# A change to a kernel

A Trainium2 kernel in Tile. Each change is traced through the code before it is run; then its result is given, and at the end why.

## The inputs

From the reference program:

~~~python
D_MODEL = 1024
BATCH = 1
SEQ = 256
DEPTH = 2
GRID_W = 64
CTX_LEN = 256
MIX_WIDTH = 2 * D_MODEL
SSD_WIDTH = D_MODEL
SSD_HEAD_DIM = 64
SSD_HEADS = SSD_WIDTH // SSD_HEAD_DIM
SSD_GROUPS = 2
SSD_HPG = SSD_HEADS // SSD_GROUPS
SSD_STATE = 128
SSD_CHUNK = 128
CONV_K = 3
CONV_CH = SSD_WIDTH + 2 * SSD_GROUPS * SSD_STATE
GLA_HEADS = 4
GLA_V_WIDTH = MIX_WIDTH - SSD_WIDTH
GLA_K_WIDTH = GLA_V_WIDTH // 2
GLA_DK = GLA_K_WIDTH // GLA_HEADS
GLA_DV = GLA_V_WIDTH // GLA_HEADS
GLA_GATE_RANK = 16
GLA_GATE_NORM = 16.0
GLA_CHUNK = 64
D_FF = 4 * D_MODEL
EPS = 1e-6
IN_COLS = (2 * SSD_WIDTH + 2 * SSD_GROUPS * SSD_STATE + 2 * SSD_HEADS
           + 2 * GLA_K_WIDTH + 2 * GLA_V_WIDTH + 2 * GLA_GATE_RANK)
kernel_name = 'hybrid_ssd_gla_prefix_dit_block'
_drawn_inputs = setup_inputs
def setup_inputs(seed: int = 0) -> dict:
    key = jax.random.key(seed)
    ks = jax.random.split(key, 24)
    D = D_MODEL
    f32 = jnp.float32
    def nrm(k, shape, scale):
        return jax.random.normal(k, shape, f32) * scale
    dt0 = jnp.exp(jax.random.uniform(ks[10], (DEPTH, 2, SSD_HEADS), f32)
                  * (math.log(0.1) - math.log(0.001)) + math.log(0.001))
    return {
        'x': nrm(ks[0], (BATCH, SEQ, D), 1.0),
        'c': nrm(ks[1], (BATCH, D), 1.0),
        'ctx': nrm(ks[2], (BATCH, CTX_LEN, D), 1.0),
        'c_ctx': nrm(ks[3], (D,), 1.0),
        'w_ada': nrm(ks[4], (DEPTH, D, 6 * D), 0.5 * D ** -0.5),
        'b_ada': nrm(ks[5], (DEPTH, 6 * D), 0.02),
        'norm1_g': 1.0 + nrm(ks[6], (DEPTH, D), 0.02),
        'w_in': nrm(ks[7], (DEPTH, D, IN_COLS), D ** -0.5),
        'conv_w': nrm(ks[8], (DEPTH, CONV_K, CONV_K, CONV_CH), 1.0 / CONV_K),
        'conv_b': nrm(ks[9], (DEPTH, CONV_CH), 0.02),
        'dt_bias': dt0 + jnp.log(-jnp.expm1(-dt0)),
        'a_log': jnp.log(jax.random.uniform(ks[11], (DEPTH, 2, SSD_HEADS), f32, minval=1.0, maxval=16.0)),
        'd_skip': 1.0 + nrm(ks[12], (DEPTH, 2, SSD_HEADS), 0.02),
        'ssd_norm_g': 1.0 + nrm(ks[13], (DEPTH, SSD_WIDTH), 0.02),
        'gla_w2': nrm(ks[14], (DEPTH, 2, GLA_GATE_RANK, GLA_K_WIDTH), GLA_GATE_RANK ** -0.5),
        'gla_b2': nrm(ks[15], (DEPTH, 2, GLA_K_WIDTH), 0.02),
        'gla_norm_g': 1.0 + nrm(ks[16], (DEPTH, GLA_DV), 0.02),
        'w_out': nrm(ks[17], (DEPTH, MIX_WIDTH, D), MIX_WIDTH ** -0.5),
        'norm2_g': 1.0 + nrm(ks[18], (DEPTH, D), 0.02),
        'w_ff1': nrm(ks[19], (DEPTH, D, D_FF), D ** -0.5),
        'w_ff2': nrm(ks[20], (DEPTH, D_FF, D), D_FF ** -0.5),
        'final_norm_g': 1.0 + nrm(ks[21], (D,), 0.02),
    }
def setup_inputs(seed=0):
    import zlib
    import numpy as np
    out = dict(_drawn_inputs(seed))
    spreads = {}
    factors = {'norm1_g': 4.978,
     'conv_b': 26.261,
     'd_skip': 200.0,
     'ssd_norm_g': 52.018,
     'gla_b2': 8.0,
     'gla_norm_g': 26.95,
     'norm2_g': 12.348,
     'final_norm_g': 20.732}
    for name, (base, spread) in spreads.items():
        noise = np.random.default_rng([zlib.crc32(name.encode()), seed]).standard_normal(out[name].shape)
        drawn = base * np.exp(spread * noise) if base else spread * noise
        out[name] = __import__('jax').numpy.asarray(drawn.astype(out[name].dtype))
    for name, factor in factors.items():
        out[name] = (out[name] * factor).astype(out[name].dtype)
    return out
~~~

## The kernel

This version passes the check below. Parts that the changes do not touch are left out, as marked.

~~~python
from contextlib import ExitStack
import concourse.bass as bass
import concourse.tile as tile
from concourse import mybir
from concourse.masks import make_identity
from concourse._compat import with_exitstack
F32 = mybir.dt.float32
BF16 = mybir.dt.bfloat16
F32R = mybir.dt.float32r
I32 = mybir.dt.int32
AF = mybir.ActivationFunctionType
ALU = mybir.AluOpType
PSUM = bass.MemoryType.PSUM
P = 128
D = 1024
KD = D // P
T = 512
EPS = 1e-6
C_Z, C_X, C_B, C_C, C_DT, C_Q, C_K, C_V, C_R, C_GA = (
    0, 1024, 2048, 2304, 2560, 2592, 3104, 3616, 4640, 5664)
@with_exitstack
def hybrid_kernel(ctx, tc, x, c, ctx_in, c_ctx, w_ada, b_ada, norm1_g, w_in, conv_w, conv_b,
# ... lines 23 to 25 left out
    V, S, G, PE = nc.vector, nc.scalar, nc.gpsimd, nc.tensor
    cp = ctx.enter_context(tc.tile_pool(name="cp", bufs=1))
    wp = ctx.enter_context(tc.tile_pool(name="wp", bufs=3))
    acc = ctx.enter_context(tc.tile_pool(name="acc", bufs=4, space=PSUM))
    spp = ctx.enter_context(tc.tile_pool(name="spp", bufs=4, space=PSUM))
    AHEAD = 700
    uid = [0]
    pool = [None]
    def nm(s):
        uid[0] += 1
        return f"{s}{uid[0]}"
    def spt():
        return spp.tile([P, 512], F32, tag="sp", name=nm("sp"))
    def act_(o, i, f, **kw):
        return S.activation(o, i, f, **kw)
    ident = cp.tile([P, P], F32, name="ident")
    make_identity(nc, ident)
    ones = cp.tile([P, 1], F32, name="ones")
    V.memset(ones, 1.0)
    mle_i = cp.tile([P, P], I32, name="mle_i")
    mge_i = cp.tile([P, P], I32, name="mge_i")
    mle = cp.tile([P, P], F32, name="mle")
    mge = cp.tile([P, P], F32, name="mge")
    for t_, sgn in ((mle_i, 1), (mle, 1), (mge_i, -1), (mge, -1)):
        G.memset(t_, 1)
        G.affine_select(t_, t_, pattern=[[sgn, P]], compare_op=ALU.is_ge, fill=0.0, base=0,
                        channel_multiplier=-sgn)
    m128 = cp.tile([P, 513], BF16, name="m128")
    m64 = cp.tile([P, 513], BF16, name="m64")
    for t_, s_ in ((m128, 128), (m64, 64)):
        V.memset(t_, 1.0)
        V.memset(t_[:, 0:513:s_], 0.0)
    sel = cp.tile([P, 48], F32R, name="sel")
    V.tensor_tensor(sel, ident[:, 0:48], ident[:, 64:112], op=ALU.add)
    comb = cp.tile([P, 2], F32, name="comb")
# ... lines 61 to 63 left out
    hT = cp.tile([P, KD, T], F32, name="hT")
    mods = [cp.tile([P, 48, 2], F32, name=f"mod{l}") for l in range(2)]
    gc1 = [cp.tile([P, KD, 2], F32, name=f"gc1_{l}") for l in range(2)]
    gc2 = [cp.tile([P, KD, 2], F32, name=f"gc2_{l}") for l in range(2)]
    cs = cp.tile([P, KD, 32], F32, name="cs")
    dtb = [cp.tile([48, 1], F32, name=f"dtb{l}") for l in range(2)]
    acol = [cp.tile([48, 1], F32, name=f"acol{l}") for l in range(2)]
    dsk = [cp.tile([P, 16], F32, name=f"dsk{l}") for l in range(2)]
    pA = cp.tile([P, P], F32, name="pA")
    pB = [cp.tile([P, 108], F32, name=f"pB{l}") for l in range(2)]
    pD = cp.tile([P, 84], F32, name="pD")
    with tc.tile_pool(name="st", bufs=1) as st:
        rD = st.tile([84, P], F32, name="rD")
# ... lines 77 to 85 left out
        for i in range(4):
            xt = st.tile([P, D], F32, name=f"xr{i}")
# ... lines 88 to 90 left out
        rA = st.tile([P, P], F32, name="rA")
# ... lines 92 to 94 left out
        rB = [st.tile([108, P], F32, name=f"rB{l}") for l in range(2)]
        for l in range(2):
            ld(rB[l], conv_w[l].rearrange("a b (f p) -> (a b f) p", p=P))
        dr = st.tile([P, 2, 2, 16], F32, name="dr")
        ld(dr, d_skip.unsqueeze(0).to_broadcast([P, 2, 2, 16]))
        for l in range(2):
# ... lines 101 to 107 left out
            V.tensor_scalar_mul(acol[l], acol[l], -1.0)
        def cols(dst, rows, n):
            ps = spt()
            PE.transpose(ps[:, 0:n], rows[0:n], ident[0:n, 0:n])
            V.tensor_copy(dst, ps[:, 0:n])
# ... lines 113 to 124 left out
    def bada(l, f):
        return pA[:, l * 48 + f:l * 48 + f + 1]
    cb_col = lambda l, f: pD[:, 16 + l * 12 + f:17 + l * 12 + f]
    sn_col = lambda l, f: pD[:, 40 + l * 8 + f:41 + l * 8 + f]
    b2_col = lambda l, d, h: pD[:, 56 + (l * 2 + d) * 4 + h:57 + (l * 2 + d) * 4 + h]
    fin_col = lambda f: pD[:, 72 + f:73 + f]
    gn_col = lambda l, f: pD[:, 80 + l * 2 + f:81 + l * 2 + f]
    cw_col = lambda l, ky, kx, f: pB[l][:, (ky * 3 + kx) * 12 + f:(ky * 3 + kx) * 12 + f + 1]
    def wraw(src, nk, ncol):
        raw = wp.tile([P, nk, ncol], F32, tag="wraw", name=nm("wr"))
        nc.sync.dma_start(raw, src.rearrange("(k p) c -> p k c", p=P))
        return raw
    def wsplit(raw, nk, ncol):
        hi = wp.tile([P, nk, ncol], F32R, tag="whi", name=nm("wh"))
        lo = wp.tile([P, nk, ncol], F32R, tag="wlo", name=nm("wl"))
        act_(hi, raw, AF.Copy)
        V.tensor_tensor(lo, raw, hi.bitcast(F32), op=ALU.subtract)
        return hi, lo
    def wblock(src, nk, ncol):
        with tc.high_priority(offset=AHEAD):
            return wsplit(wraw(src, nk, ncol), nk, ncol)
    def mm3(ps, a, b, start, stop):
        PE.matmul(ps, lhsT=a[0], rhs=b[0], start=start, stop=False)
        PE.matmul(ps, lhsT=a[0], rhs=b[1], start=False, stop=False)
        PE.matmul(ps, lhsT=a[1], rhs=b[0], start=False, stop=stop)
    def ada(l, blocks, rb=1):
        for b in blocks:
            ps = spt()
            for half in range(8 // rb):
                raw = pool[0].tile([P, rb, 512], F32, tag="t" if rb == 1 else "wada", name=nm("wa"))
                nc.sync.dma_start(raw, w_ada[l, half * rb * P:(half + 1) * rb * P, b * 512:b * 512 + 512]
                                  .rearrange("(k p) c -> p k c", p=P))
                for kk in range(rb):
                    k = half * rb + kk
                    j = k % 4
                    PE.matmul(ps[32 * j:32 * j + 32, :], lhsT=cs[:, k, :], rhs=raw[:, kk, :],
                              start=k < 4, stop=k >= 4, tile_position=(0, 32 * j))
            part = pool[0].tile([P, 512], F32, tag="t", name=nm("ada"))
            act_(part, ps, AF.Copy)
            p2 = spt()
            for i in range(4):
                PE.matmul(p2[:, 2 * i:2 * i + 2], lhsT=part[:, i * P:(i + 1) * P], rhs=comb,
                          start=True, stop=True)
            V.tensor_tensor(mods[l][:, b * 4:b * 4 + 4, :],
                            p2[:, 0:8].rearrange("p (a b) -> p a b", b=2),
                            pA[:, l * 48 + b * 4:l * 48 + b * 4 + 4].unsqueeze(2).to_broadcast([P, 4, 2]),
                            op=ALU.add)
    def gains(l, which):
        gc = (gc1, gc2)[which][l]
        s0 = 8 + 24 * which
        g0 = 96 + 16 * which + 8 * l
        V.scalar_tensor_tensor(gc, mods[l][:, s0:s0 + 8, :], 1.0,
                               pA[:, g0:g0 + 8].unsqueeze(2).to_broadcast([P, KD, 2]),
                               op0=ALU.add, op1=ALU.mult)
        return gc
    def rsqrt(src, n, mean, eps=EPS):
        v = cp.tile([P, n], F32, tag=f"rsv{n}", name=nm("rsv"), bufs=3)
        y = cp.tile([P, n], F32, tag=f"rsy{n}", name=nm("rsy"), bufs=3)
        t_ = cp.tile([P, n], F32, tag=f"rst{n}", name=nm("rst"), bufs=3)
        V.tensor_scalar(v, src, mean, eps, op0=ALU.mult, op1=ALU.add)
        act_(t_, v, AF.Ln)
        act_(y, t_, AF.Exp, scale=-0.5)
        V.tensor_tensor(t_, y, y, op=ALU.mult)
        V.tensor_tensor(t_, t_, v, op=ALU.mult)
        V.tensor_scalar(t_, t_, -0.5, 1.5, op0=ALU.mult, op1=ALU.add)
        V.tensor_tensor(y, y, t_, op=ALU.mult)
        return y
    def rms_stats(t0):
        n = (T - t0) // P
        ss = spt()
        for f in range(KD):
            sq = pool[0].tile([P, T], F32, tag="t", name=nm("sq"))
            act_(sq[:, t0:T], hT[:, f, t0:T], AF.Square)
            for i in range(n):
                PE.matmul(ss[:, i:i + 1], lhsT=sq[:, t0 + i * P:t0 + (i + 1) * P], rhs=ones,
                          start=f == 0 and i == 0, stop=f == KD - 1 and i == n - 1)
        return rsqrt(ss[:, 0:n], n, 1.0 / D)
    def segs(t0):
        return [(0, 256, 1), (256, 512, 0)] if t0 == 0 else [(256, 512, 0)]
    def norm_u(l, which, t0):
        y = rms_stats(t0)
        n = (T - t0) // P
        gc = gains(l, which)
        bc = spt()
        for i in range(n):
            PE.matmul(bc[:, t0 + i * P:t0 + (i + 1) * P], lhsT=y[:, i:i + 1].to_broadcast([P, P]),
                      rhs=ident, start=True, stop=True)
        u = []
        for f in range(KD):
            uh = pool[0].tile([P, T], F32R, tag="t", name=nm("uh"))
            ul = pool[0].tile([P, T], F32R, tag="t", name=nm("ul"))
            t_ = pool[0].tile([P, T], F32, tag="t", name=nm("nt"))
            V.tensor_tensor(t_[:, t0:T], hT[:, f, t0:T], bc[:, t0:T], op=ALU.mult)
            for a, b, v in segs(t0):
                V.tensor_scalar(t_[:, a:b], t_[:, a:b], gc[:, f, v:v + 1],
                                mods[l][:, 24 * which + f, v:v + 1], op0=ALU.mult, op1=ALU.add)
            act_(uh[:, t0:T], t_[:, t0:T], AF.Copy)
            V.tensor_tensor(ul[:, t0:T], t_[:, t0:T], uh[:, t0:T].bitcast(F32), op=ALU.subtract)
            u.append((uh, ul))
        return u
    def usl(u, k, a, b):
        return (u[k][0][:, a:b], u[k][1][:, a:b])
    def wsl(w, k, a, b):
        return (w[0][:, k, a:b], w[1][:, k, a:b])
    def proj_fm(w, u, c0, n, t0, evac, nk=KD):
        ncol = 256 if n % 256 == 0 else 128
        bk = 1024 // ncol
        for b in range(n // ncol):
            cc = c0 + b * ncol
            ws = [wblock(w[i * bk * P:(i + 1) * bk * P, cc:cc + ncol], bk, ncol) for i in range(nk // bk)]
            for f in range(ncol // P):
                ps = acc.tile([P, T], F32, tag="acc", name=nm("acc"))
                for k in range(nk):
                    mm3(ps[:, t0:T], wsl(ws[k // bk], k % bk, f * P, (f + 1) * P), usl(u, k, t0, T),
                        k == 0, k == nk - 1)
                with tc.high_priority(offset=AHEAD):
                    evac(b * (ncol // P) + f, ps)
    def proj_fk(w, u, c0, t0, evac, f0=0):
        pss = [acc.tile([P, T], F32, tag="acc", name=nm("acc")) for _ in range(4)]
        for b in range(4):
            wb = wblock(w[b * 2 * P:(b + 1) * 2 * P, c0:c0 + 512], 2, 512)
            for kk in range(2):
                k = b * 2 + kk
                for f in range(4):
                    mm3(pss[f][:, t0:T], wsl(wb, kk, f * P, (f + 1) * P), usl(u, k, t0, T), k == 0, k == KD - 1)
        for f in range(4):
            with tc.high_priority(offset=AHEAD):
                evac(f0 + f, pss[f])
    def proj_tm(w, u, c0, t0, evac):
        tl = list(range(t0 // P, 4))
        pss = {i: acc.tile([P, T], F32, tag="acc", name=nm("acc")) for i in tl}
        for b in range(4):
            wb = wblock(w[b * 2 * P:(b + 1) * 2 * P, c0:c0 + 512], 2, 512)
            for i in tl:
                for kk in range(2):
                    k = b * 2 + kk
                    mm3(pss[i], usl(u, k, i * P, (i + 1) * P), wsl(wb, kk, 0, 512), k == 0, k == KD - 1)
        for i in tl:
            with tc.high_priority(offset=AHEAD):
                evac(i, pss[i])
    def small(l, u):
        wv = w_in[l].rearrange("(k p) c -> p k c", p=P)
        w2 = mp.tile([112, 512], F32, tag="w2", name=nm("w2"), bufs=1)
        ps = acc.tile([P, T], F32, tag="acc", name=nm("acc"))
        for b in range(2):
            raw = wp.tile([P, 4, 112], F32, tag="wraw", name=nm("wr"))
# ... lines 271 to 281 left out
        ga = mp.tile([112, T], F32, tag="ga", name=nm("ga"), bufs=1)
        act_(ga[64:112], ps[64:112], AF.Copy)
        sA = mp.tile([112, T], F32, tag="t", name=nm("sA"))
        sB = mp.tile([112, T], F32, tag="t", name=nm("sB"))
        t1 = mp.tile([48, T], F32, tag="t", name=nm("t1"))
        t2 = mp.tile([48, T], F32, tag="t", name=nm("t2"))
        ahl = mp.tile([112, T], F32R, tag="ahl", name=nm("ahl"), bufs=1)
# ... lines 289 to 292 left out
        act_(t2, t2, AF.Exp, scale=-1.0)
        act_(t2, t2, AF.Ln, bias=1.0)
        V.scalar_tensor_tensor(t1, t1, 0.0, t2, op0=ALU.max, op1=ALU.add)
# ... lines 296 to 311 left out
        for s_ in (sA, sB):
# ... lines 313 to 315 left out
            tm = mp.tile([P, 4, 112], F32, tag=f"tm{len(tms)}", name=nm("tm"), bufs=1)
            act_(tm, pt[:, 0:448].rearrange("p (i r) -> p i r", r=112), AF.Copy)
            tms.append(tm)
        naf = mp.tile([P, 4, 16], F32, tag="naf", name=nm("naf"), bufs=1)
        V.tensor_scalar_mul(naf, tms[0][:, :, 0:16], -1.0)
        decs = []
        for d in range(2):
            pd = spt()
            row = P - 1 if d == 0 else 0
            for i in range(4):
                PE.matmul(pd[:, i * 16:i * 16 + 16], lhsT=ident[:, row:row + 1].to_broadcast([P, P]),
                          rhs=tms[1][:, i, 32 * d:32 * d + 16], start=True, stop=True)
            dec = mp.tile([P, 4, 16], F32, tag=f"dec{d}", name=nm("dec"), bufs=1)
            V.tensor_copy(dec, pd[:, 0:64].rearrange("p (i r) -> p i r", r=16))
            decs.append(dec)
        return dict(ga=ga, w2=w2, ahl=ahl, tm1=tms[0], naf=naf, tm2=tms[1], dec=decs)
    def mt(n="t"):
        return mp.tile([P, T], F32, tag="t", name=nm(n))
    def conv(l, f, ps, t0, dst):
        a = mt("cv")
        act_(a[:, t0:T], ps[:, t0:T], AF.Identity, bias=cb_col(l, f), scale=cw_col(l, 1, 1, f))
        if t0 == 0:
            for kx, o0, i0 in ((0, 1, 0), (2, 0, 1)):
                V.scalar_tensor_tensor(a[:, o0:o0 + 255], ps[:, i0:i0 + 255], cw_col(l, 1, kx, f),
                                       a[:, o0:o0 + 255], op0=ALU.mult, op1=ALU.add)
        a3 = a[:, 256:512].rearrange("p (y x) -> p y x", x=64)
        p3 = ps[:, 256:512].rearrange("p (y x) -> p y x", x=64)
        for ky in range(3):
            for kx in range(3):
                if ky == 1 and kx == 1:
                    continue
                y0, y1 = max(0, 1 - ky), min(4, 5 - ky)
                x0, x1 = max(0, 1 - kx), min(64, 65 - kx)
                V.scalar_tensor_tensor(a3[:, y0:y1, x0:x1],
                                       p3[:, y0 + ky - 1:y1 + ky - 1, x0 + kx - 1:x1 + kx - 1],
                                       cw_col(l, ky, kx, f), a3[:, y0:y1, x0:x1],
                                       op0=ALU.mult, op1=ALU.add)
        act_(dst[:, t0:T], a[:, t0:T], AF.Silu)
    def bcast(ap, n):
        return ap.unsqueeze(2).to_broadcast([ap.shape[0], ap.shape[1], n])
    def to_tok(src, dst):
        ps = spt()
        for i in range(4):
            PE.transpose(ps[:, i * P:(i + 1) * P], src[:, i * P:(i + 1) * P], ident)
        act_(dst, ps.rearrange("p (i c) -> p i c", c=P), AF.Copy)
    def to_heads(slabs, tl, gcol):
        t0 = tl[0] * P
        ps = spt()
        for i in tl:
            PE.transpose(ps[:, i * P:(i + 1) * P], slabs(i), ident)
        hh = mp.tile([P, T], F32R, tag="t", name=nm("hh"))
        hl = mp.tile([P, T], F32R, tag="t", name=nm("hl"))
        act_(hh[:, t0:T], ps[:, t0:T], AF.Copy, scale=gcol)
        V.scalar_tensor_tensor(hl[:, t0:T], ps[:, t0:T], gcol, hh[:, t0:T].bitcast(F32),
                               op0=ALU.mult, op1=ALU.subtract)
        return hh, hl
    def ssd_in(l, g, u, t0, after=None):
        r = {}
        xt = mp.tile([P, 4, 512], F32, tag="A", bufs=NA, name=nm("xt"))
        r["x"] = xt
        def evX(f, ps):
            sx = mt("sx")
            conv(l, g * 4 + f, ps, 0, sx)
            to_tok(sx, xt[:, :, f * P:(f + 1) * P])
        if after is not None:
            proj_fk(w_in[l], u, C_X + g * 512, 0, evX)
            r["sm"] = after()
        else:
            proj_fm(w_in[l], u, C_X + g * 512, 512, 0, evX)
        r["B"] = mt("BT")
        r["C"] = mt("CT")
        bt = mt("Bt").rearrange("p (i c) -> p i c", c=P)
        r["Bt"] = bt
        def evB(f, ps):
            conv(l, 8 + g, ps, 0, r["B"])
            to_tok(r["B"], bt)
        proj_fm(w_in[l], u, C_B + g * P, P, 0, evB)
        proj_fm(w_in[l], u, C_C + g * P, P, t0, lambda f, ps: conv(l, 10 + g, ps, t0, r["C"]))
        zt = mp.tile([P, 4, 512], F32, tag="A", bufs=NA, name=nm("zt"))
        r["z"] = zt
        proj_tm(w_in[l], u, C_Z + g * 512, t0, lambda i, ps: act_(zt[:, i, :], ps, AF.Silu))
        return r
    def ssd_scan(l, g, r, sm, t0):
        tl = list(range(t0 // P, 4))
        n = len(tl)
        BT, CT, Bt, xt, zt = r["B"], r["C"], r["Bt"], r["x"], r["z"]
        tm1, tm2, dec, ahl, naf = sm["tm1"], sm["tm2"], sm["dec"], sm["ahl"], sm["naf"]
        x4 = xt.rearrange("p i (h q) -> p i h q", q=64)
        y = mp.tile([P, 4, 512], F32, tag="A", bufs=NA, name=nm("y"))
        H = {}
        for d, order in ((0, (0, 1, 2, 3)), (1, (1, 0, 3, 2))):
            prev = None
            hst = mp.tile([P, 3, 512], F32, tag="A", bufs=NA, name=nm("H"))
            for idx, i in enumerate(order):
                H[d, i] = prev
                if idx == 3:
                    break
                xw = mt("xw")
                V.tensor_tensor(xw.rearrange("p (h q) -> p h q", q=64), x4[:, i],
                                bcast(tm2[:, i, 64 + 32 * d + 8 * g:72 + 32 * d + 8 * g], 64), op=ALU.mult)
                ps = spt()
                PE.matmul(ps, lhsT=Bt[:, i, :], rhs=xw, start=True, stop=True)
                nh = hst[:, idx]
                if prev is None:
                    act_(nh, ps, AF.Copy)
                else:
                    V.tensor_tensor(nh.rearrange("p (h q) -> p h q", q=64),
                                    prev.rearrange("p (h q) -> p h q", q=64),
# ... lines 424 to 429 left out
        for i in tl:
            for d in range(2):
                if H[d, i] is None:
                    continue
                ps = spt()
                PE.matmul(ps, lhsT=CT[:, i * P:(i + 1) * P], rhs=H[d, i], start=True, stop=True)
                e = bcast(tm2[:, i, 32 * d + 8 * g:32 * d + 8 * g + 8], 64)
                t_ = mt("yo")
                V.tensor_tensor(t_.rearrange("p (h q) -> p h q", q=64),
                                ps.rearrange("p (h q) -> p h q", q=64), e, op=ALU.mult)
                V.tensor_tensor(y[:, i], y[:, i], t_, op=ALU.add)
        pc = spt()
        for i in tl:
            PE.matmul(pc[:, i * P:(i + 1) * P], lhsT=BT[:, i * P:(i + 1) * P], rhs=CT[:, i * P:(i + 1) * P],
                      start=True, stop=True)
        cbf, cbb = mt("cbf"), mt("cbb")
        def v3(t_):
            return t_[:, t0:T].rearrange("p (i t) -> p i t", t=P)
        for dst, m in ((cbf, mle), (cbb, mge)):
            V.tensor_tensor(v3(dst), v3(pc), m.unsqueeze(1).to_broadcast([P, n, P]), op=ALU.mult)
        for hp in range(4):
            py = spt()
            for hh in range(2):
                hg = g * 8 + hp * 2 + hh
                gm = mt("gm")
                w = mt("w")
                for d in range(2):
                    pa = spt()
                    rr = 32 * d + hg
                    PE.matmul(pa[:, t0:T], lhsT=sel[0:112, rr:rr + 1].to_broadcast([112, P]),
                              rhs=ahl[:, t0:T], start=True, stop=True)
                    if d == 0:
                        for i in tl:
                            sl = slice(i * P, (i + 1) * P)
                            act_(gm[:, sl], pa[:, sl], AF.Identity, bias=naf[:, i, hg:hg + 1])
                    else:
                        for i in tl:
                            sl = slice(i * P, (i + 1) * P)
                            V.scalar_tensor_tensor(gm[:, sl], pa[:, sl], tm1[:, i, rr:rr + 1], gm[:, sl],
                                                   op0=ALU.subtract, op1=ALU.min)
                act_(gm[:, t0:T], gm[:, t0:T], AF.Exp)
                for i in tl:
                    sl = slice(i * P, (i + 1) * P)
                    act_(w[:, sl], cbf[:, sl], AF.Copy, scale=tm1[:, i, 64 + hg:65 + hg])
                    V.scalar_tensor_tensor(w[:, sl], cbb[:, sl], tm1[:, i, 96 + hg:97 + hg], w[:, sl],
                                           op0=ALU.mult, op1=ALU.add)
                V.tensor_tensor(w[:, t0:T], w[:, t0:T], gm[:, t0:T], op=ALU.mult)
                for i in tl:
                    PE.matmul(py[:, i * P + hh * 64:i * P + hh * 64 + 64], lhsT=w[:, i * P:(i + 1) * P],
# ... lines 479 to 481 left out
        ss = cp.tile([P, 4], F32, tag="ss", name=nm("ss"), bufs=2)
        for i in tl:
            V.tensor_tensor(y[:, i], y[:, i], zt[:, i], op=ALU.mult)
            act_(mt("sq"), y[:, i], AF.Square, accum_out=ss[:, i:i + 1])
        rs = rsqrt(ss[:, tl[0]:4], n, 1.0 / 512)
        for i in tl:
            V.tensor_scalar(y[:, i], y[:, i], rs[:, i - tl[0]:i - tl[0] + 1], None, op0=ALU.mult)
        return [to_heads(lambda i: y[:, i, f * P:(f + 1) * P], tl, sn_col(l, g * 4 + f)) for f in range(4)]
    def gla_in(l, p, u, t0):
        r = {"q": [], "k": []}
        def ev(key, t0_):
            def f_(f, ps):
                t_ = mt(key)
                act_(t_[:, t0_:T], ps[:, t0_:T], AF.Copy)
                r[key].append(t_)
            return f_
        proj_fm(w_in[l], u, C_K + p * 256, 256, 0, ev("k", 0))
        proj_fm(w_in[l], u, C_Q + p * 256, 256, t0, ev("q", t0))
        vt = mp.tile([P, 4, 512], F32, tag="A", bufs=NA, name=nm("vt"))
        rt = mp.tile([P, 4, 512], F32, tag="A", bufs=NA, name=nm("rt"))
        proj_tm(w_in[l], u, C_V + p * 512, 0, lambda i, ps: act_(vt[:, i, :], ps, AF.Copy))
        proj_tm(w_in[l], u, C_R + p * 512, t0, lambda i, ps: act_(rt[:, i, :], ps, AF.Silu))
        r["v"], r["r"] = vt, rt
        return r
    def gla_head(l, h, r, sm, t0):
        hh = h % 2
# ... lines 508 to 510 left out
        q, k, vt, rt = r["q"][hh], r["k"][hh], r["v"], r["r"]
        vsl = lambda i: vt[:, i, hh * 256:hh * 256 + 256]
        ql, kl, dc = [], [], []
        def v4(t_):
            return t_.rearrange("p (i s t) -> p i s t", s=2, t=64)
        for d in range(2):
            pg = spt()
            PE.matmul(pg, lhsT=sm["w2"][64 + 32 * d:80 + 32 * d, h * P:(h + 1) * P],
                      rhs=sm["ga"][64 + 32 * d:80 + 32 * d, :], start=True, stop=True)
            t1, t2 = mt("g1"), mt("g2")
            b2 = b2_col(l, d, h)
            V.tensor_scalar(t1, pg, b2, 0.0, op0=ALU.add, op1=ALU.min)
            act_(t2, pg, AF.Abs, bias=b2)
            act_(t2, t2, AF.Exp, scale=-1.0)
            act_(t2, t2, AF.Ln, bias=1.0)
            V.tensor_tensor(t1, t1, t2, op=ALU.subtract)
            if d == 0:
                V.tensor_tensor_scan(t2, m64[:, 0:T], t1, 0.0, op0=ALU.mult, op1=ALU.add)
            else:
                V.tensor_tensor_scan(t2[:, ::-1], m64[:, 1:T + 1][:, ::-1], t1[:, ::-1], 0.0,
                                     op0=ALU.mult, op1=ALU.add)
            act_(t1, t2, AF.Exp, scale=1.0 / 16)
            act_(t2, t2, AF.Exp, scale=-1.0 / 16)
            dd = mp.tile([P, 4, 2], F32, tag="dd", name=nm("dd"), bufs=4)
            e4 = v4(t1)
            V.tensor_copy(dd, e4[:, :, :, 63 if d == 0 else 0])
            qk = mp.tile([P, 2, 4, 3, 64], F32, tag="A", bufs=NA, name=nm("qk"))
            qq, kk = qk[:, 0], qk[:, 1]
            for s in range(2):
                V.scalar_tensor_tensor(qq[:, i0:4, 2 * s, :], v4(q)[:, i0:4, s], float(P) ** -0.5,
                                       e4[:, i0:4, s], op0=ALU.mult, op1=ALU.mult)
            V.tensor_tensor(kk[:, :, 0:3:2, :], v4(k), v4(t2), op=ALU.mult)
            first, second = (0, 1) if d == 0 else (1, 0)
            V.tensor_tensor(qq[:, i0:4, 1, :], qq[:, i0:4, 2 * second, :],
                            bcast(dd[:, i0:4, first], 64), op=ALU.mult)
# ... lines 546 to 550 left out
        sst = mp.tile([P, 2, 3, 256], F32, tag="A", bufs=NA, name=nm("St"))
        for d, order in ((0, (0, 1, 2, 3)), (1, (1, 0, 3, 2))):
            ko = 64 if d == 0 else 0
            pk = spt()
            km = mt("km")
            o3 = order[:3]
            for i in o3:
                PE.transpose(pk[:, i * P:(i + 1) * P], kl[d][:, i, ko:ko + P], ident)
            lo_, hi_ = min(o3) * P, (max(o3) + 1) * P
            if d == 0:
                act_(km[:, lo_:hi_], pk[:, lo_:hi_], AF.Copy)
            else:
                act_(km[:, 0:256], pk[:, 0:256], AF.Copy)
                act_(km[:, 384:512], pk[:, 384:512], AF.Copy)
            prev = None
            first, second = (0, 1) if d == 0 else (1, 0)
            for idx, i in enumerate(order):
                St[d, i] = prev
                if idx == 3:
                    break
                ps = spt()
                PE.matmul(ps[:, 0:256], lhsT=km[:, i * P:(i + 1) * P], rhs=vsl(i), start=True, stop=True)
                ns = sst[:, d, idx]
                d1 = dc[d][:, i, first:first + 1]
                d2 = dc[d][:, i, second:second + 1]
                if prev is None:
                    act_(ns, ps[:, 0:256], AF.Copy, scale=d2)
                else:
                    V.scalar_tensor_tensor(ns, prev, d1, ps[:, 0:256], op0=ALU.mult, op1=ALU.add)
                    V.tensor_scalar(ns, ns, d2, None, op0=ALU.mult)
                prev = ns
        att = []
        for d in range(2):
            pa = spt()
            for i in tl:
                for s in range(2):
                    PE.matmul(pa[64 * s:64 * s + 64, i * P:(i + 1) * P], lhsT=kl[d][:, i, 128 * s:128 * s + 64],
                              rhs=ql[d][:, i, 64 * s:64 * s + P], start=True, stop=True,
                              tile_position=(0, 64 * s))
            at = mt("at")
            G.memset(at, 0.0)
            m = mle_i if d == 0 else mge_i
            V.copy_predicated(at[:, t0:T].rearrange("p (i t) -> p i t", t=P),
                              m.unsqueeze(1).to_broadcast([P, n, P]),
                              pa[:, t0:T].rearrange("p (i t) -> p i t", t=P))
            att.append(at)
        V.tensor_tensor(att[0][:, t0:T], att[0][:, t0:T], att[1][:, t0:T], op=ALU.add)
        ss = cp.tile([P, 4], F32, tag="ss", name=nm("ss"), bufs=2)
        pos = {}
        for i in tl:
            if i % 2 == 0:
                po = spt()
            p_ = po[:, (i % 2) * 256:(i % 2) * 256 + 256]
            pos[i] = p_
            ops = [(att[0][:, i * P:(i + 1) * P], vsl(i))]
            for d in range(2):
                if St[d, i] is not None:
                    ops.append((ql[d][:, i, 64 * d:64 * d + P], St[d, i]))
            for j, (a, b) in enumerate(ops):
                PE.matmul(p_, lhsT=a, rhs=b, start=j == 0, stop=j == len(ops) - 1)
            act_(mt("sq")[:, 0:256], p_, AF.Square, accum_out=ss[:, i:i + 1])
        rs = rsqrt(ss[:, i0:4], n, 1.0 / 256)
        ozs = {}
        for i in tl:
            if i % 2 == 0:
                ozs[i] = mp.tile([P, 2, 256], F32, tag="t", name=nm("oz"))
                ozs[i + 1] = ozs[i]
            V.scalar_tensor_tensor(ozs[i][:, i % 2], pos[i], rs[:, i - i0:i - i0 + 1], rt[:, i, hh * 256:hh * 256 + 256],
                                   op0=ALU.mult, op1=ALU.mult)
        return [to_heads(lambda i: ozs[i][:, i % 2, f * P:(f + 1) * P], tl, gn_col(l, f)) for f in range(2)]
    def add_res(l, which, t0):
        def ev(f, ps):
            for a, b, v in segs(t0):
                V.scalar_tensor_tensor(hT[:, f, a:b], ps[:, a:b], mods[l][:, 16 + 24 * which + f, v:v + 1],
                                       hT[:, f, a:b], op0=ALU.mult, op1=ALU.add)
        return ev
    def out_part(l, row0, hd, t0):
        proj_fm(w_out[l, row0:row0 + 512], hd, 0, D, t0, add_res(l, 0, t0), nk=4)
    def ff(l, u, t0, hook):
        for qt in range(4):
            hid = []
            def ev(f, ps):
                hh = fp.tile([P, T], F32R, tag="t", name=nm("fh"))
                hl = fp.tile([P, T], F32R, tag="t", name=nm("fl"))
                t_ = fp.tile([P, T], F32, tag="t", name=nm("ft"))
                act_(t_[:, t0:T], ps[:, t0:T], AF.Relu)
                act_(hh[:, t0:T], t_[:, t0:T], AF.Square)
                V.tensor_tensor(t_[:, t0:T], t_[:, t0:T], t_[:, t0:T], op=ALU.mult)
                V.tensor_tensor(hl[:, t0:T], t_[:, t0:T], hh[:, t0:T].bitcast(F32), op=ALU.subtract)
                hid.append((hh, hl))
            if qt == 0:
                proj_fk(w_ff1[l], u, 0, t0, ev)
                proj_fm(w_ff1[l], u, 512, 512, t0, ev)
            else:
                proj_fm(w_ff1[l], u, qt * 1024, 1024, t0, ev)
            hook(qt)
            proj_fm(w_ff2[l, qt * 1024:(qt + 1) * 1024], hid, 0, D, t0, add_res(l, 1, t0))
    NA, NT = 7, 39
    with tc.tile_pool(name="sa", bufs=6, reuse_waits="tile") as sa:
        pool[0] = sa
        ada(0, range(0, 4), 4)
    for l in range(2):
        t0 = 0 if l == 0 else 256
        with tc.tile_pool(name=f"mp{l}", bufs=NT, reuse_waits="tile") as mp:
            pool[0] = mp
            u = norm_u(l, 0, 0)
            s0 = ssd_in(l, 0, u, t0, lambda: small(l, u))
            sm = s0["sm"]
            if l == 0:
                ada(0, (4, 5))
            hs0 = ssd_scan(l, 0, s0, sm, t0)
            s1 = ssd_in(l, 1, u, t0)
            out_part(l, 0, hs0, t0)
            hs1 = ssd_scan(l, 1, s1, sm, t0)
            g0 = gla_in(l, 0, u, t0)
            if l == 0:
                ada(0, range(6, 9))
            hg0 = gla_head(l, 0, g0, sm, t0) + gla_head(l, 1, g0, sm, t0)
            g1 = gla_in(l, 1, u, t0)
            if l == 0:
                ada(0, range(9, 12))
            hg1 = gla_head(l, 2, g1, sm, t0) + gla_head(l, 3, g1, sm, t0)
            out_part(l, 512, hs1, t0)
            out_part(l, 1024, hg0, t0)
            out_part(l, 1536, hg1, t0)
        with tc.tile_pool(name=f"fp{l}", bufs=54, reuse_waits="tile") as fp:
            pool[0] = fp
            u = norm_u(l, 1, t0)
            ff(l, u, t0, (lambda qt: ada(1, range(qt * 3, qt * 3 + 3))) if l == 0 else (lambda qt: None))
    with tc.tile_pool(name="op", bufs=4, reuse_waits="tile") as op:
        pool[0] = op
        pts = []
        for i in range(2):
            for b in range(2):
                pts.append((i, b, acc.tile([P, T], F32, tag="acc", name=nm("acc"))))
        for f in range(KD):
            V.tensor_scalar(hT[:, f, 0:256], hT[:, f, 256:T], fin_col(f), None, op0=ALU.mult)
            for i, b, ps in pts:
                if f // 4 == b:
                    PE.transpose(ps[:, f % 4 * P:f % 4 * P + P], hT[:, f, i * P:(i + 1) * P], ident)
        y = rms_stats(256)
        for i, b, ps in pts:
            ot = op.tile([P, 512], F32, tag="ot", name=nm("ot"))
# ... lines 694 to 698 left out
_INS = ['x', 'c', 'ctx', 'c_ctx', 'w_ada', 'b_ada', 'norm1_g', 'w_in', 'conv_w', 'conv_b', 'dt_bias', 'a_log',
        'd_skip', 'ssd_norm_g', 'gla_w2', 'gla_b2', 'gla_norm_g', 'w_out', 'norm2_g', 'w_ff1', 'w_ff2',
        'final_norm_g']
_OUTS = [((1, 256, 1024), 'float32')]
def kernel(**inputs):
# ... lines 704 to 710 left out
    for name in _INS:
        a = _np.ascontiguousarray(inputs[name])
        arrays[f"in_{name}_dram"] = a
        args.append(nc.dram_tensor(f"in_{name}_dram", a.shape, _mybir.dt.from_np(a.dtype), kind="ExternalInput").ap())
    for i, (shape, dtype) in enumerate(_OUTS):
        dt = _mybir.dt.from_np(_np.dtype(dtype))
        args.append(nc.dram_tensor(f"out_{i}_dram", shape, dt, kind="ExternalOutput").ap())
# ... lines 718 to 723 left out
~~~

## The check

Each version is built for the chip and then run in the instruction-level simulator with its race detector on. The run must end, and the outputs must be finite and agree with the reference within bounds. A version can fail by a data race, a semaphore race, a deadlock, NaN or inf, wrong values, a read of memory that it has not written, or a refusal by the build. The simulator fills memory that was never written with NaN and refuses most reads of bytes that still belong to an earlier tile. Tile gives a tile its slot at its first write; tiles of one tag take their slots in the order in which the code first writes them, while other ready work may be reordered; a deadlock over slots is found when the kernel is built.

## Change 1, to the kernel above

~~~diff
--- before.py
+++ after.py
@@ -140,26 +140,34 @@
         act_(hi, raw, AF.Copy)
         V.tensor_tensor(lo, raw, hi.bitcast(F32), op=ALU.subtract)
         return hi, lo
+    fill = []
+    nblk = [0]
     def wblock(src, nk, ncol):
+        nblk[0] += 1
+        if fill and nblk[0] % 4 == 0:
+            ada(*fill.pop(0))
         with tc.high_priority(offset=AHEAD):
             return wsplit(wraw(src, nk, ncol), nk, ncol)
     def mm3(ps, a, b, start, stop):
         PE.matmul(ps, lhsT=a[0], rhs=b[0], start=start, stop=False)
         PE.matmul(ps, lhsT=a[0], rhs=b[1], start=False, stop=False)
         PE.matmul(ps, lhsT=a[1], rhs=b[0], start=False, stop=stop)
-    def ada(l, blocks, rb=1):
+    def ada(l, blocks, rb=2):
         for b in blocks:
             ps = spt()
             for half in range(8 // rb):
-                raw = pool[0].tile([P, rb, 512], F32, tag="t" if rb == 1 else "wada", name=nm("wa"))
-                nc.sync.dma_start(raw, w_ada[l, half * rb * P:(half + 1) * rb * P, b * 512:b * 512 + 512]
-                                  .rearrange("(k p) c -> p k c", p=P))
+                src = w_ada[l, half * rb * P:(half + 1) * rb * P, b * 512:b * 512 + 512]
+                if rb == 2:
+                    raw = wraw(src, rb, 512)
+                else:
+                    raw = pool[0].tile([P, rb, 512], F32, tag="wada", name=nm("wa"))
+                    nc.sync.dma_start(raw, src.rearrange("(k p) c -> p k c", p=P))
                 for kk in range(rb):
                     k = half * rb + kk
                     j = k % 4
                     PE.matmul(ps[32 * j:32 * j + 32, :], lhsT=cs[:, k, :], rhs=raw[:, kk, :],
                               start=k < 4, stop=k >= 4, tile_position=(0, 32 * j))
-            part = pool[0].tile([P, 512], F32, tag="t", name=nm("ada"))
+            part = cp.tile([P, 512], F32, tag="part", name=nm("ada"))
             act_(part, ps, AF.Copy)
             p2 = spt()
             for i in range(4):
@@ -331,8 +339,10 @@
         return dict(ga=ga, w2=w2, ahl=ahl, tm1=tms[0], naf=naf, tm2=tms[1], dec=decs)
     def mt(n="t"):
         return mp.tile([P, T], F32, tag="t", name=nm(n))
+    def sc(n="s"):
+        return mp.tile([P, T], F32, tag="s", bufs=NS, name=nm(n))
     def conv(l, f, ps, t0, dst):
-        a = mt("cv")
+        a = mp.tile([P, T], F32, tag="cv", bufs=NC, name=nm("cv"))
         act_(a[:, t0:T], ps[:, t0:T], AF.Identity, bias=cb_col(l, f), scale=cw_col(l, 1, 1, f))
         if t0 == 0:
             for kx, o0, i0 in ((0, 1, 0), (2, 0, 1)):
@@ -350,7 +360,9 @@
                                        p3[:, y0 + ky - 1:y1 + ky - 1, x0 + kx - 1:x1 + kx - 1],
                                        cw_col(l, ky, kx, f), a3[:, y0:y1, x0:x1],
                                        op0=ALU.mult, op1=ALU.add)
+        dst = a if dst is None else dst
         act_(dst[:, t0:T], a[:, t0:T], AF.Silu)
+        return dst
     def bcast(ap, n):
         return ap.unsqueeze(2).to_broadcast([ap.shape[0], ap.shape[1], n])
     def to_tok(src, dst):
@@ -374,8 +386,7 @@
         xt = mp.tile([P, 4, 512], F32, tag="A", bufs=NA, name=nm("xt"))
         r["x"] = xt
         def evX(f, ps):
-            sx = mt("sx")
-            conv(l, g * 4 + f, ps, 0, sx)
+            sx = conv(l, g * 4 + f, ps, 0, None)
             to_tok(sx, xt[:, :, f * P:(f + 1) * P])
         if after is not None:
             proj_fk(w_in[l], u, C_X + g * 512, 0, evX)
@@ -410,7 +421,7 @@
                 H[d, i] = prev
                 if idx == 3:
                     break
-                xw = mt("xw")
+                xw = sc("xw")
                 V.tensor_tensor(xw.rearrange("p (h q) -> p h q", q=64), x4[:, i],
                                 bcast(tm2[:, i, 64 + 32 * d + 8 * g:72 + 32 * d + 8 * g], 64), op=ALU.mult)
                 ps = spt()
@@ -434,7 +445,7 @@
                 ps = spt()
                 PE.matmul(ps, lhsT=CT[:, i * P:(i + 1) * P], rhs=H[d, i], start=True, stop=True)
                 e = bcast(tm2[:, i, 32 * d + 8 * g:32 * d + 8 * g + 8], 64)
-                t_ = mt("yo")
+                t_ = sc("yo")
                 V.tensor_tensor(t_.rearrange("p (h q) -> p h q", q=64),
                                 ps.rearrange("p (h q) -> p h q", q=64), e, op=ALU.mult)
                 V.tensor_tensor(y[:, i], y[:, i], t_, op=ALU.add)
@@ -442,7 +453,7 @@
         for i in tl:
             PE.matmul(pc[:, i * P:(i + 1) * P], lhsT=BT[:, i * P:(i + 1) * P], rhs=CT[:, i * P:(i + 1) * P],
                       start=True, stop=True)
-        cbf, cbb = mt("cbf"), mt("cbb")
+        cbf, cbb = sc("cbf"), sc("cbb")
         def v3(t_):
             return t_[:, t0:T].rearrange("p (i t) -> p i t", t=P)
         for dst, m in ((cbf, mle), (cbb, mge)):
@@ -451,8 +462,8 @@
             py = spt()
             for hh in range(2):
                 hg = g * 8 + hp * 2 + hh
-                gm = mt("gm")
-                w = mt("w")
+                gm = sc("gm")
+                w = sc("w")
                 for d in range(2):
                     pa = spt()
                     rr = 32 * d + hg
@@ -482,7 +493,7 @@
         ss = cp.tile([P, 4], F32, tag="ss", name=nm("ss"), bufs=2)
         for i in tl:
             V.tensor_tensor(y[:, i], y[:, i], zt[:, i], op=ALU.mult)
-            act_(mt("sq"), y[:, i], AF.Square, accum_out=ss[:, i:i + 1])
+            act_(sc("sq"), y[:, i], AF.Square, accum_out=ss[:, i:i + 1])
         rs = rsqrt(ss[:, tl[0]:4], n, 1.0 / 512)
         for i in tl:
             V.tensor_scalar(y[:, i], y[:, i], rs[:, i - tl[0]:i - tl[0] + 1], None, op0=ALU.mult)
@@ -517,7 +528,7 @@
             pg = spt()
             PE.matmul(pg, lhsT=sm["w2"][64 + 32 * d:80 + 32 * d, h * P:(h + 1) * P],
                       rhs=sm["ga"][64 + 32 * d:80 + 32 * d, :], start=True, stop=True)
-            t1, t2 = mt("g1"), mt("g2")
+            t1, t2 = sc("g1"), sc("g2")
             b2 = b2_col(l, d, h)
             V.tensor_scalar(t1, pg, b2, 0.0, op0=ALU.add, op1=ALU.min)
             act_(t2, pg, AF.Abs, bias=b2)
@@ -552,7 +563,7 @@
         for d, order in ((0, (0, 1, 2, 3)), (1, (1, 0, 3, 2))):
             ko = 64 if d == 0 else 0
             pk = spt()
-            km = mt("km")
+            km = sc("km")
             o3 = order[:3]
             for i in o3:
                 PE.transpose(pk[:, i * P:(i + 1) * P], kl[d][:, i, ko:ko + P], ident)
@@ -587,7 +598,7 @@
                     PE.matmul(pa[64 * s:64 * s + 64, i * P:(i + 1) * P], lhsT=kl[d][:, i, 128 * s:128 * s + 64],
                               rhs=ql[d][:, i, 64 * s:64 * s + P], start=True, stop=True,
                               tile_position=(0, 64 * s))
-            at = mt("at")
+            at = sc("at")
             G.memset(at, 0.0)
             m = mle_i if d == 0 else mge_i
             V.copy_predicated(at[:, t0:T].rearrange("p (i t) -> p i t", t=P),
@@ -596,7 +607,7 @@
             att.append(at)
         V.tensor_tensor(att[0][:, t0:T], att[0][:, t0:T], att[1][:, t0:T], op=ALU.add)
         ss = cp.tile([P, 4], F32, tag="ss", name=nm("ss"), bufs=2)
-        pos = {}
+        pos, ozs = {}, {}
         for i in tl:
             if i % 2 == 0:
                 po = spt()
@@ -608,13 +619,12 @@
                     ops.append((ql[d][:, i, 64 * d:64 * d + P], St[d, i]))
             for j, (a, b) in enumerate(ops):
                 PE.matmul(p_, lhsT=a, rhs=b, start=j == 0, stop=j == len(ops) - 1)
-            act_(mt("sq")[:, 0:256], p_, AF.Square, accum_out=ss[:, i:i + 1])
+            if i % 2 == 0:
+                oz = sc("oz").rearrange("p (i c) -> p i c", c=256)
+            ozs[i] = oz
+            act_(oz[:, i % 2], p_, AF.Square, accum_out=ss[:, i:i + 1])
         rs = rsqrt(ss[:, i0:4], n, 1.0 / 256)
-        ozs = {}
         for i in tl:
-            if i % 2 == 0:
-                ozs[i] = mp.tile([P, 2, 256], F32, tag="t", name=nm("oz"))
-                ozs[i + 1] = ozs[i]
             V.scalar_tensor_tensor(ozs[i][:, i % 2], pos[i], rs[:, i - i0:i - i0 + 1], rt[:, i, hh * 256:hh * 256 + 256],
                                    op0=ALU.mult, op1=ALU.mult)
         return [to_heads(lambda i: ozs[i][:, i % 2, f * P:(f + 1) * P], tl, gn_col(l, f)) for f in range(2)]
@@ -626,7 +636,7 @@
         return ev
     def out_part(l, row0, hd, t0):
         proj_fm(w_out[l, row0:row0 + 512], hd, 0, D, t0, add_res(l, 0, t0), nk=4)
-    def ff(l, u, t0, hook):
+    def ff(l, u, t0):
         for qt in range(4):
             hid = []
             def ev(f, ps):
@@ -643,9 +653,8 @@
                 proj_fm(w_ff1[l], u, 512, 512, t0, ev)
             else:
                 proj_fm(w_ff1[l], u, qt * 1024, 1024, t0, ev)
-            hook(qt)
             proj_fm(w_ff2[l, qt * 1024:(qt + 1) * 1024], hid, 0, D, t0, add_res(l, 1, t0))
-    NA, NT = 7, 39
+    NA, NT, NS, NC = 6, 32, 8, 3
     with tc.tile_pool(name="sa", bufs=6, reuse_waits="tile") as sa:
         pool[0] = sa
         ada(0, range(0, 4), 4)
@@ -653,30 +662,32 @@
         t0 = 0 if l == 0 else 256
         with tc.tile_pool(name=f"mp{l}", bufs=NT, reuse_waits="tile") as mp:
             pool[0] = mp
+            if l == 0:
+                fill += [(0, (b,)) for b in range(4, 12)]
             u = norm_u(l, 0, 0)
             s0 = ssd_in(l, 0, u, t0, lambda: small(l, u))
             sm = s0["sm"]
-            if l == 0:
-                ada(0, (4, 5))
             hs0 = ssd_scan(l, 0, s0, sm, t0)
             s1 = ssd_in(l, 1, u, t0)
-            out_part(l, 0, hs0, t0)
             hs1 = ssd_scan(l, 1, s1, sm, t0)
             g0 = gla_in(l, 0, u, t0)
-            if l == 0:
-                ada(0, range(6, 9))
+            out_part(l, 0, hs0, t0)
             hg0 = gla_head(l, 0, g0, sm, t0) + gla_head(l, 1, g0, sm, t0)
             g1 = gla_in(l, 1, u, t0)
-            if l == 0:
-                ada(0, range(9, 12))
             hg1 = gla_head(l, 2, g1, sm, t0) + gla_head(l, 3, g1, sm, t0)
             out_part(l, 512, hs1, t0)
             out_part(l, 1024, hg0, t0)
             out_part(l, 1536, hg1, t0)
-        with tc.tile_pool(name=f"fp{l}", bufs=54, reuse_waits="tile") as fp:
+            while fill:
+                ada(*fill.pop(0))
+        with tc.tile_pool(name=f"fp{l}", bufs=56, reuse_waits="tile") as fp:
             pool[0] = fp
+            if l == 0:
+                fill += [(1, (b,)) for b in range(12)]
             u = norm_u(l, 1, t0)
-            ff(l, u, t0, (lambda qt: ada(1, range(qt * 3, qt * 3 + 3))) if l == 0 else (lambda qt: None))
+            ff(l, u, t0)
+            while fill:
+                ada(*fill.pop(0))
     with tc.tile_pool(name="op", bufs=4, reuse_waits="tile") as op:
         pool[0] = op
         pts = []
~~~

### Trace

1. The hunks in order.
   - `wblock` counts calls, and on every fourth one pops an `ada` block from `fill`.
   - `ada` defaults to `rb=2`. It loads through `wraw` (tag `wraw`, 3 bufs), and `part` moves to `cp` (tag `part`, 1 buf).
   - `sc` is a new tag `s` with NS=8. `conv` takes its accumulator from tag `cv` with NC=3 and may apply Silu in place.
   - `evX` uses that in-place tile.
   - xw, yo, cbf, cbb, gm, w, sq, g1, g2, km and at move from `t` to `s`.
   - The GLA square is written into the `oz` tile, which is then overwritten.
   - `ff` loses its hook.
   - NA goes 7→6 and NT goes 39→32. The fp pool goes 54→56.
   - The body fills `fill` and drains it at the end of each pool. `out_part(l, 0, hs0, t0)` moves from before the second `ssd_scan` to after `gla_in(l, 0, ...)`.

2. Does `ada` inside `wblock` recurse? `ada` calls `wraw`, not `wblock`, so there is no recursion. The `wraw` tile is `[P, 2, 512]`, 4 KiB per partition, the same as the `[P, 4, 256]` and `[P, 2, 512]` blocks already under that tag. The matmul takes `cs` and `raw`, both F32, as before.

3. Are the modulation values written before they are read? In layer 0, `norm_u(l, 0, 0)` reads columns 0 to 15, from blocks 0 to 3 in pool `sa`. `add_res(l, 0, t0)` reads columns 16 to 23, blocks 4 and 5. Those are the first two pops, at calls 4 and 8: `proj_fk` makes 4 calls and the next projections (B, C, z) make more, all ahead of the first `out_part`. Blocks 6 to 11 are drained by `while fill` before the fp pool. Layer 1's blocks are drained after `ff`. Every write precedes its reads in the program, and Tile orders the rest.

4. `part` with one buffer: act Copy writes it, four matmuls read it, and the next `ada` waits for those matmuls. They wait only for an `spp` tile `p2`, and four of those rotate. No cycle appears here.

5. Tag `s`, 8 slots. In `ssd_scan`, cbf and cbb live through the head loop with gm and w, so 4 are live plus a pair in flight. In `gla_head`, g1 and g2 are short-lived, km is used for one d, two `at` tiles live until the output matmuls, and two `oz` tiles live until `to_heads`. That is at most about 5 that must coexist, so 8 suffices.

6. In-place Silu: `dst = a if dst is None else dst` writes `a[:, t0:T]` elementwise from itself with the same pattern, and `evX` passes t0=0, so all 512 columns are written before `to_tok` reads them. The `oz` halves are each written by Square before the STT overwrites them. `pos[i]` still comes from PSUM. Values hold.

7. Tag `A`, 6 slots: `ssd_in` has xt and zt, and the scan adds y and two hst, making 5. In GLA, vt, rt, two qk and sst make 5. The later first writes wait on tiles whose last readers come earlier in the program. This closes.

8. Tag `t`, 32 slots: does the moved `out_part` leave room? Layer 0, t0=0, tiles live by program order:
   - `u`: `uh` and `ul` for 8 values of f, 16 tiles, needed until the last projection of `gla_in(l, 1, ...)`.
   - After the first scan: `to_heads` returns `hh, hl` for 4 values of f, so hs0 is 8 tiles. Its only readers are the matmuls of `out_part(l, 0, hs0, t0)`.
   - `ssd_in(l, 1)`: BT, CT, Bt, 16+8+3 = 27. Fits.
   - `ssd_scan(l, 1)`: hs1 adds 8. BT, CT and Bt have all been read before the `to_heads` calls, so 16+8+8 = 32. Exactly full.
   - `gla_in(l, 0)`: `ev` does `t_ = mt(key)`, two tiles for k and two for q. The first k tile needs a 33rd slot.

9. Can a release come from elsewhere? The three holders are:
   - `u`: still read by the q, v and r projections of this very `gla_in`, by `gla_in(l, 1)`, and so on.
   - hs1: read only by `out_part(l, 512, hs1, t0)`, near the end.
   - hs0: read by `out_part(l, 0, ...)`, now placed after `gla_in(l, 0)`.
   
   So only hs0 could free a slot, and only if that `out_part` runs ahead of the k evacuation.

10. Can it be reordered ahead? `out_part` runs `proj_fm`, whose `ps = acc.tile(..., tag="acc")` comes from a tag of 4 bufs, and tiles of one tag are first written in program order. Ahead of it in `acc` are k (2 tiles, f=0,1), q (2), v (4, one per i in `proj_tm`) and r (4). The two k accumulators stay held until `act_(t_[:, t0_:T], ps[:, t0_:T], AF.Copy)` runs, which lacks a `t` slot. The two q accumulators are held likewise. All 4 acc slots are then occupied, so v's first matmul into `pss` has at most none to take, and `out_part`'s accumulators stand behind those. The cycle is: k evacuation needs a `t` slot, which needs hs0 released, which needs `out_part` matmuls, which need acc slots, which need the k evacuation.

11. Could a smaller count hide in left-out lines? Those lines of `small`, `ssd_scan` and `gla_head` could only add `t` tiles; the holders counted are all printed. A second overflow stands further on: u 16, hs1 8 and hg0 8 make 32 before `gla_in(l, 1)` asks for four more, with `out_part(l, 512, ...)` later still.

12. Space: mp's large tags (`t` and `A`, then also `s` and `cv`) go from 39·2+7·8 = 134 KiB to (32+8+3)·2+6·8 = 134 KiB, cp gains 2 KiB for `part`, and fp grows 4 KiB to 112 KiB, below mp. The growth is small, and the full total cannot be formed.

13. Weighing: steps 2 to 7 close, and step 12 shows little growth. The slot shortage of steps 8 to 10 depends on no schedule, since every holder's release lies behind the blocked write. The forecast is that the build finds a deadlock over tag `t` at the first k tile of `gla_in(0, 0)`, before anything is run.

Verdict before the run: it deadlocks (chance of passing: 6 in 100).

### Result

The version deadlocked.

~~~text
DeadlockException: Deadlock detected!
Tile k419_2325 (needed by I-2326, InstActivation from kernel.py::40) is waiting for a slot of tag 't' of pool 'mp0' (bufs=32); all of that tag's slots are held by hh238_1376, hh241_1385, hh244_1394, hh247_1403, hh401_2257, hh404_2266, hh407_2275, hh410_2284, hl239_1377, hl242_1386, hl245_1395, hl248_1404, hl402_2258, hl405_2267, hl408_2276, hl411_2285, uh46_383, uh49_391, uh52_399, uh55_407, uh58_415, uh61_423, uh64_431, uh67_439, ul47_384, ul50_392, ul53_400, ul56_408, ul59_416, ul62_424, ul65_432, ul68_440.
Tile acc441_2447 (needed by I-2457, InstMatmult from kernel.py::152) is waiting for a slot of tag 'acc' of pool 'acc' (bufs=4); all of that tag's slots are held by acc418_2300, acc420_2327, acc435_2391, acc437_2418.
Tile wh462_2568 (needed by I-2570, InstActivation from kernel.py::40) is waiting for a slot of tag 'whi' of pool 'wp' (bufs=3); all of that tag's slots are held by wh446_2453, wh449_2483, wh452_2513.
Tile wr474_2664 (needed by I-2665, InstDMACopy from kernel.py::135) is waiting for a slot of tag 'wraw' of pool 'wp' (bufs=3); all of that tag's slots are held by wr461_2566, wr468_2604, wr471_2634.
If the tiles on a line above must be live at the same time, raise bufs= for their tag or give some of them another tag.
  line 729, in kernel: with _tile.TileContext(nc) as tc:
~~~

## Trying a fix

Steps 8 to 10 found it: k419_2325 lacks a `t` slot among 16 `u`, 8 hs0 and 8 hs1 tiles (bufs=32). `out_part` can be put ahead of `gla_in` in `acc` order; step 11's overflow can be cured in the same way. Raising NT costs SBUF.

~~~diff
--- before.py
+++ after.py
@@ -671,10 +671,10 @@
             s1 = ssd_in(l, 1, u, t0)
             hs1 = ssd_scan(l, 1, s1, sm, t0)
+            out_part(l, 0, hs0, t0)
             g0 = gla_in(l, 0, u, t0)
-            out_part(l, 0, hs0, t0)
             hg0 = gla_head(l, 0, g0, sm, t0) + gla_head(l, 1, g0, sm, t0)
+            out_part(l, 512, hs1, t0)
             g1 = gla_in(l, 1, u, t0)
             hg1 = gla_head(l, 2, g1, sm, t0) + gla_head(l, 3, g1, sm, t0)
-            out_part(l, 512, hs1, t0)
             out_part(l, 1024, hg0, t0)
             out_part(l, 1536, hg1, t0)
~~~

With hs0 consumed first, `gla_in(l, 0)` starts from 24 `t` tiles and reaches 28; hg0 brings the count to exactly 32 once q and k are read. Consuming hs1 then leaves 24, and the second projection reaches 28. The residual additions only change order. No space is added by the patch, but change 1's `part` makes the SBUF total tight, and left-out tiles could still expose a fault. A pass is likely. Chance of passing: 84 in 100.

The patched version passed the check.

The run confirms that the deadlock is gone and that the `s`, `A` and SBUF sizes suffice in the check; the patched version was not run on a chip. It cures the fault. The hs1 move rests on step 11's count, and no run tested it alone. "The residual additions only change order" is inexact: their mutual order stays 0, 512, 1024, 1536. Given up: change 1's placing of hs0's `out_part` between `gla_in` and `gla_head`.

## Why change 1 failed

A blocked first write deadlocks when every release of its tag lies behind it. The stated Tile rule fixes that here: tiles of one tag are first written in code order, so the accumulators of `out_part` cannot pass those of `gla_in`. Before the change, `NT` was 39 and `out_part(l, 0, hs0, t0)` stood before the second scan, so hs0's slots came free ahead of the k tiles.

On a chip. The build stops while the instructions are being ordered, so no program exists and nothing reaches a chip.

The trace in hindsight. The verdict before the run was right. Steps 8 to 10 decided it: the count of 32 and the `acc` order match the message, holder for holder. Step 11 asked whether left-out lines changed the count; the list of holders settles that for this point. Its second overflow, before `gla_in(l, 1, ...)`, was never reached by a run: the build stopped at the first, and the patched version frees hs1's slots ahead of it. Step 3 misplaces some `ada` blocks: `wblock` pops blocks 6 to 11 at calls 12 to 32, all by the end of `gla_in(l, 0, ...)`, and layer 1's twelve blocks during `ff`, so the `while fill` loops find nothing left; its conclusion that the writes precede their reads stands. Step 5 keeps both `at` tiles until the output matmuls, but `att[1]` is last read by the sum into `att[0]`; its bound only errs high.

To carry over. When a change cuts a tag's bufs or moves the last reader of tiles in that tag later, count the tiles still live at each first write, and check whether the releasing instruction stands behind that write, directly or through another tag's slots.
